# A change to a kernel

A Trainium2 kernel in Tile. Each change is traced through the code before it is run; then its result is given, and at the end why.

## The inputs

From the reference program:

~~~python
D_MODEL = 1024
BATCH = 1
SEQ = 256
DEPTH = 2
CTX_LEN = 256
GRID_W = 64
N_MOD = 9
D_FF = 2816
NA_HEADS = 6
NA_HEAD_DIM = 64
NA_WIDTH = NA_HEADS * NA_HEAD_DIM
NA_WIN_R = 8
NA_WIN_C = 16
SG_GROUPS = 4
SG_GROUP_DIM = 64
SG_WIDTH = SG_GROUPS * SG_GROUP_DIM
SG_CHUNK = 128
RET_HEADS = 6
RET_HEAD_DIM = 64
RET_WIDTH = RET_HEADS * RET_HEAD_DIM
RET_CHUNK = 128
D_MIX = NA_WIDTH + SG_WIDTH + RET_WIDTH
IN_COLS = 3 * NA_WIDTH + 2 * SG_WIDTH + 5 * RET_WIDTH
ROPE_BASE = 10000.0
ROPE_FREQS = RET_HEAD_DIM // 4
RMS_EPS = 1e-6
LN_EPS = 1e-5
kernel_name = 'hybrid_na_gmlp_retention_dit_block'
_first_inputs = setup_inputs
_narrow_inputs = setup_inputs
~~~

The reference program's inputs, by name, type and shape:

~~~text
x: float32 [1, 256, 1024]
c: float32 [1, 1024]
ctx: float32 [1, 256, 1024]
c_ctx: float32 [1024]
ada_w: float32 [2, 1024, 9216]
ada_b: float32 [2, 9216]
norm_w: float32 [2, 3, 1024]
ffn_w1: float32 [2, 2, 1024, 5632]
ffn_w2: float32 [2, 2, 2816, 1024]
mix_w_in: float32 [2, 1024, 3584]
mix_w_out: float32 [2, 1024, 1024]
na_q_norm: float32 [2, 64]
na_k_norm: float32 [2, 64]
na_rpb: float32 [2, 6, 15, 31]
sg_w: float32 [2, 4, 128, 128]
sg_b: float32 [2, 4, 128]
sg_ln_w: float32 [2, 256]
sg_ln_b: float32 [2, 256]
ret_decay_logit: float32 [2, 2, 6]
ret_gn_w: float32 [2, 384]
~~~

## The kernel

This version passes the check below. Parts that the changes do not touch are left out, as marked.

~~~python
from contextlib import ExitStack
import numpy as np
import concourse.bass as bass
import concourse.tile as tile
from concourse import mybir
from concourse._compat import with_exitstack
F32 = mybir.dt.float32
F32R = mybir.dt.float32r
AF = mybir.ActivationFunctionType
ALU = mybir.AluOpType
AX = mybir.AxisListType
PSUM = bass.MemoryType.PSUM
D = 1024
L = 2
T = 256
NT = 2 * T
KT = D // 128
FF = 2816
JH = FF // 128 // 2
NH = 6
HD = 64
# ... lines 22 to 25 left out
LN_EPS = 1e-5
RAW_BUFS = 3
HL_BUFS = 4
# ... lines 29 to 35 stand in the diff
NADEPTH = (3, 2)
KEYS = 2
DEC = ((6, 22), (6, 14))
BACK = (9, 8, 6, 4, 2)
NM = (4, 2)
# ... lines 41 to 47 stand in the diff
class Stream:
    def __init__(self, nc, pool, chunks):
        self.nc, self.pool, self.chunks = nc, pool, chunks
        self.raw, self.parts = {}, {}
        self.high = {}
        self.auto = True
        self.cap = len(chunks)
        self.n_load = self.n_high = self.n_split = self.n_take = 0
    def _load(self):
        i = self.n_load
        ap = self.chunks[i]
        t = self.pool.tile([128, CHUNK], F32, tag="wr", name="wr", bufs=RAW_BUFS)
        self.nc.sync.dma_start(out=t[:, : ap.shape[1]], in_=ap)
        self.raw[i] = t
        self.n_load += 1
    def _high(self):
# ... lines 64 to 66 left out
        h = self.pool.tile([128, CHUNK], F32R, tag="wh", name="wh", bufs=HL_BUFS)
        n = self.chunks[i].shape[1]
# ... lines 69 to 71 left out
    def _split(self):
        i = self.n_split
        n = self.chunks[i].shape[1]
        if self.n_high <= i:
            self._high()
        t, h = self.raw.pop(i), self.high.pop(i)
        lo = self.pool.tile([128, CHUNK], F32R, tag="wl", name="wl", bufs=HL_BUFS)
# ... lines 79 to 81 left out
    def high_to(self, upto):
        while self.n_high < min(upto, self.cap):
            self._high()
    def loads(self, upto):
        if self.auto:
            self.load_to(upto)
    def load_to(self, upto):
        while self.n_load < min(upto, self.cap):
            self._load()
    def prefetch(self, ahead):
        while self.n_split < min(self.n_take + ahead, self.cap):
            self._split()
            self.loads(self.n_split + RAW_BUFS)
    def split_to(self, upto):
        self.prefetch(upto - self.n_take)
    def take(self, ahead=AHEAD):
        while self.n_split <= self.n_take:
            self._split()
        self.loads(self.n_split + RAW_BUFS)
        p = self.parts.pop(self.n_take)
        self.n_take += 1
        self.prefetch(ahead)
        return p
@with_exitstack
def tile_hybrid_dit(ctx: ExitStack, tc: tile.TileContext, t_x, t_c, t_cb, t_ada0, t_ada, t_adab, t_nw, t_w1, t_w2,
                    t_wi, t_wo, t_qkw, t_bias, t_sgw, t_sgb, t_lnwb, t_lg, t_gnw, t_tab, t_id, t_sel, out):
    nc = tc.nc
    V, S, G, PE, SP = nc.vector, nc.scalar, nc.gpsimd, nc.tensor, nc.sync
    const = ctx.enter_context(tc.tile_pool(name="const", bufs=1))
    wpool = ctx.enter_context(tc.tile_pool(name="w", bufs=1))
    act = ctx.enter_context(tc.tile_pool(name="act", bufs=1))
    psum = ctx.enter_context(tc.tile_pool(name="psum", bufs=1, space=PSUM))
# ... lines 114 to 121 left out
    chunks = []
    for l in range(L):
        for f in range(2):
# ... lines 125 to 131 stand in the diff
    ws = Stream(nc, wpool, chunks)
    bg = []
    pace = [0.0, 0.0]
    due = []
    def later(w, fn):
        due.append([w, fn])
        due.sort(key=lambda d: d[0])
    def flush_due():
        while due:
            due.pop(0)[1]()
    def ready(f):
        return getattr(f, "when", lambda: True)()
    def pump(w=1.0):
        for d in due:
            d[0] -= w
        while due and due[0][0] <= 0:
            due.pop(0)[1]()
        pace[1] += w * pace[0]
        while bg and pace[1] >= 1.0 and ready(bg[0]):
            pace[1] -= 1.0
            bg.pop(0)()
        pace[1] = min(pace[1], 1.0)
        if not bg:
            pace[1] = 0.0
    def drain_bg(n=None):
        while bg and (n is None or n > 0):
            bg.pop(0)()
            if n is not None:
                n -= 1
# ... lines 161 to 173 left out
    with tc.manual_schedule():
        xT = act.tile([128, KT, NT], F32, name="xT")
        for h in range(2):
            SP.dma_start(out=xT[:, 4 * h:4 * h + 4, 0:T], in_=t_x[:, 4 * h:4 * h + 4, 0:T])
        cs = const.tile([128, KT, 32], F32, name="cs")
        SP.dma_start(out=cs, in_=t_c)
        ident = const.tile([128, 128], F32, name="ident")
        SP.dma_start(out=ident, in_=t_id)
        sel = const.tile([128, 10], F32, name="sel")
        SP.dma_start(out=sel, in_=t_sel)
        adab = const.tile([128, L, 72], F32, name="adab")
        SP.dma_start(out=adab, in_=t_adab)
# ... lines 186 to 192 stand in the diff
                      ("mf", 128), ("mb", 128), ("g1", 256), ("g2", 256), ("lf", 2), ("lb", 2)):
            off[nm] = slice(o, o + n)
            o += n
        ones = const.tile([128, HD], F32, name="ones")
        V.memset(ones, 1.0)
        mhalf = const.tile([128, 16], F32, name="mhalf")
        V.memset(mhalf, -0.5)
        lg = const.tile([128, 36], F32, name="lg")
        qkw = const.tile([128, L, 2], F32, name="qkw")
        gnw = const.tile([128, L, 3], F32, name="gnw")
        lnwb = const.tile([128, L, 2, 2], F32, name="lnwb")
        hTh = act.tile([128, KT, NT + 2], F32R, name="hTh")
# ... lines 205 to 227 stand in the diff
                mo = mod[l][:, 8 * r:8 * r + 8, 0:n]
                V.tensor_tensor(out=mo, in0=mo, in1=adab[:, l, 8 * r:8 * r + 8].unsqueeze(2).to_broadcast([128, KT, n]),
                                op=ALU.add)
                i, k = divmod(r, 3)
                if k == 1:
                    V.scalar_tensor_tensor(out=amul[l][:, i, :, 0:n], in0=mo, scalar=1.0,
                                           in1=nw[:, l, i, :].unsqueeze(2).to_broadcast([128, KT, n]),
# ... lines 235 to 245 stand in the diff
        class Norm:
            def __init__(self, l, i, s):
                self.l, self.i, self.s = l, i, s
                self.sl = slice(s * T, s * T + T)
                self.n = 0
                self.direct = 0 if (l, i) == (L - 1, 2) else 1
                self.ts, self.last, self.done = {}, [], set()
                self.pend = None
                feeds[l, i, s] = self
            def add(self, m):
                first = self.n == 0
                if first:
                    sq = norm_p.tile([128, T], F32, tag=f"acc{self.s}", name="acc")
                else:
                    sq = norm_p.tile([128, T], F32, tag="t", name="sq", bufs=4)
                S.activation(out=sq, in_=xT[:, m, self.sl], func=AF.Square)
                if first:
                    self.acc = sq
                elif self.n < KT - self.direct:
                    V.tensor_tensor(out=self.acc, in0=self.acc, in1=sq, op=ALU.add)
                else:
                    self.last.append(sq)
                self.n += 1
            def stats(self, bank=a_bank):
                ps = bank("ss")
                for t in range(2):
                    for n, sq in enumerate([self.acc] + self.last):
                        PE.matmul(out=ps[:, t:t + 1], lhsT=sq[:, 128 * t:128 * t + 128], rhs=ones[:, 0:1],
                                  start=n == 0, stop=n == len(self.last))
                v = norm_p.tile([128, 2], F32, tag=f"v{self.s}", name="v")
                V.tensor_scalar(out=v, in0=ps[:, 0:2], scalar1=1.0 / D, scalar2=RMS_EPS, op0=ALU.mult, op1=ALU.add)
                r = norm_p.tile([128, 2], F32, tag=f"r{self.s}", name="r")
# ... lines 278 to 284 left out
            def low(self, kt):
                l, i, s = self.l, self.i, self.s
                V.scalar_tensor_tensor(out=hTl[:, kt, self.sl], in0=self.ts[kt],
                                       scalar=mod[l][:, 24 * i + kt, s:s + 1],
                                       in1=hTh[:, kt, self.sl].bitcast(F32), op0=ALU.add, op1=ALU.subtract)
                self.done.add(kt)
            def settle(self):
                if self.pend is not None:
                    self.low(self.pend)
                    self.pend = None
            def scale(self, kts=range(KT)):
                l, i, s = self.l, self.i, self.s
                for kt in kts:
                    t = self.ts[kt] = norm_p.tile([128, T], F32, tag="t", name="t", bufs=4)
# ... lines 299 to 309 left out
            def raw(self, kt):
                x, a, h = xT[:, kt, self.sl], amul[self.l][:, self.i, kt, self.s:self.s + 1], hTh[:, kt, T:NT]
                S.activation(out=h, in_=x, func=AF.Copy, scale=a)
                V.scalar_tensor_tensor(out=hTl[:, kt, T:NT], in0=x, scalar=a, in1=h.bitcast(F32), op0=ALU.mult,
                                       op1=ALU.subtract)
                self.done.add(kt)
            def raw_shift(self):
                m = mod[self.l][:, 24 * self.i:24 * self.i + KT, self.s:self.s + 1].to_broadcast([128, KT, 2])
                h = hTh[:, :, NT:NT + 2]
                S.copy(out=h, in_=m)
                V.tensor_tensor(out=hTl[:, :, NT:NT + 2], in0=m, in1=h.bitcast(F32), op=ALU.subtract)
# ... lines 321 to 324 left out
        def todo(norms, steps):
            at = ws.n_take
# ... lines 327 to 330 left out
            do = (scale, lambda k: ws.high_to(at + k), lambda k: ws.split_to(at + k))
            return [lambda k=k: do[k // 10](k % 10) for k in steps]
        def hand_over(norms, steps):
            flush_due()
            fs = todo(norms, steps)
# ... lines 336 to 338 left out
            for n, f in enumerate(fs[2:]):
# ... lines 340 to 342 left out
        def residual(l, i, m, ps, c0, streams):
            for s in streams:
# ... lines 345 to 350 left out
        LEAD = {
            "start": [],
            "ffn": ([(c, k) for k in range(3) for c in range(2)] + [(2, k) for k in range(3)] +
                    [(c, 3) for c in range(3)] + [(3, k) for k in range(4)] +
                    [(c, k) for k in range(4, KT) for c in range(4)]),
            "mix": ([(c, k) for k in range(4) for c in range(2)] + [(c, k) for c in (2, 3) for k in range(4)] +
                    [(c, k) for k in range(4, KT) for c in range(4)]),
# ... lines 358 to 374 stand in the diff
                    V.tensor_tensor(out=x[n], in0=hTh[:, k, c].bitcast(F32), in1=hTl[:, k, c].bitcast(F32), op=ALU.add)
                def high(i, n, sign=1.0):
                    S.activation(out=self.th[:, i, k0], in_=x[n], func=AF.Copy, scale=sign)
                def low(i, n, sign=1.0):
                    V.scalar_tensor_tensor(out=self.tl[:, i, k0], in0=x[n], scalar=sign,
                                           in1=self.th[:, i, k0].bitcast(F32), op0=ALU.mult, op1=ALU.subtract)
                def comb(n, p, r, op):
                    V.tensor_tensor(out=x[n], in0=x[p], in1=x[r], op=op)
                def normed(f):
                    f.when = lambda: all(kt in feeds[self.l, 2 * self.f, n].done for kt in range(KT) for n in range(2))
                    return f
                sub = ALU.subtract
                return [normed(lambda: (work(), whole(0, k0, b))), lambda: whole(1, k0, a),
                        lambda: (comb(1, 1, 0, sub), high(0, 1)), lambda: whole(2, k1, b),
                        lambda: low(0, 1), lambda: (comb(0, 2, 0, sub), high(2, 0)),
                        lambda: (comb(2, 2, 1, ALU.add), high(1, 2, -1.0)), lambda: low(2, 0),
                        lambda: whole(0, k1, a), lambda: low(1, 2, -1.0),
                        lambda: (comb(0, 2, 0, sub), high(3, 0)), lambda: low(3, 0)]
            def load(self, j):
                if j >= 2 * JH:
                    return
# ... lines 396 to 402 stand in the diff
                self.raw["q", j] = q
            def add(self, j):
                if j >= 2 * JH:
                    return
                g, u, q = t_w1[self.l, self.f, j, 0], t_w1[self.l, self.f, j, 1], self.raw["q", j]
                G.dma_start(out=q[:, 0:512], in_=u[:, 512:1024], accum_op=ALU.add)
                G.dma_start(out=q[:, 512:1024], in_=g[:, 0:512], accum_op=ALU.add)
            def load_u(self, j):
                if j >= 2 * JH:
                    return
                r = self.raw["u", j] = self.pool.tile([128, 512], F32, tag="ur", name="ur", bufs=1)
                SP.dma_start(out=r, in_=t_w1[self.l, self.f, j, 1][:, 512:1024])
            def high(self, w, j):
                if w == "u":
                    h = self.pool.tile([128, 512], F32R, tag="uh", name="uh", bufs=1)
                else:
                    h = wpool.tile([128, CHUNK], F32R, tag="wh", name="wh", bufs=HL_BUFS)
                S.copy(out=h, in_=self.raw[w, j])
                self.part[w, j] = [h]
            def low(self, w, j):
                h = self.part[w, j][0]
                if w == "u":
                    lo = self.pool.tile([128, 512], F32R, tag="ul", name="ul", bufs=1)
                else:
                    lo = wpool.tile([128, CHUNK], F32R, tag="wl", name="wl", bufs=HL_BUFS)
                V.tensor_tensor(out=lo, in0=self.raw[w, j], in1=h.bitcast(F32), op=ALU.subtract)
                self.part[w, j].append(lo)
            def second(self, j):
                r = self.raw["r", j]
                G.tensor_tensor(out=r[:, 0:512], in0=r[:, 0:512], in1=self.raw["q", j][:, 0:512], op=ALU.add)
            def fourth(self, j):
                r = self.raw["r", j]
                V.tensor_tensor(out=r[:, 512:1024], in0=r[:, 512:1024], in1=r[:, 0:512], op=ALU.add)
            def prepare(self, j):
# ... lines 437 to 443 stand in the diff
                    if t in ("x0", "x1", "c0", "c1"):
                        c = slice(0, T) if t[0] == "x" else slice(T, NT)
# ... lines 446 to 449 left out
                    PE.matmul(out=ps, lhsT=wh[:, cw], rhs=th, start=n == 0, stop=False)
                    PE.matmul(out=ps, lhsT=wh[:, cw], rhs=tl, start=False, stop=False)
# ... lines 452 to 460 stand in the diff
                    return t.rearrange("p (n t) -> p n t", n=2)
                def twice(t):
# ... lines 463 to 485 left out
                for w in "gqru":
                    self.part.pop((w, j))
                    self.raw.pop((w, j), None)
        def ffn(l, f, lead, norms, steps=None, tail=None):
            i = 2 * f
            one = lead == "one"
# ... lines 492 to 503 stand in the diff
                    def gate_raw(j, gs, us):
                        t = [fp.tile([128, T + 2], F32, tag="tr", name="tr", bufs=4) for k in range(2)]
                        for k, ps in enumerate((gs, us)):
                            V.tensor_tensor(out=t[k], in0=ps[:, 0:T + 2], in1=feeds[l, i, 0].rows, op=ALU.mult)
                        sg = fp.tile([128, T], F32, tag="sg", name="sg", bufs=2)
                        S.activation(out=sg, in_=t[0][:, 0:T], func=AF.Silu, bias=t[0][:, T:T + 1])
                        V.scalar_tensor_tensor(out=sg, in0=t[1][:, 0:T], scalar=t[1][:, T:T + 1], in1=sg, op0=ALU.add,
                                               op1=ALU.mult)
                        S.copy(out=aTh[:, j, 0:T], in_=sg)
                        V.tensor_tensor(out=aTl[:, j, 0:T], in0=sg, in1=aTh[:, j, 0:T].bitcast(F32), op=ALU.subtract)
# ... lines 514 to 520 stand in the diff
                    def gated(j, sg, between=None):
                        S.copy(out=aTh[:, j], in_=sg)
                        if between:
                            between()
                        V.tensor_tensor(out=aTl[:, j], in0=sg, in1=aTh[:, j].bitcast(F32), op=ALU.subtract)
                    def up(w, p, a, b, kt):
                        assert all(kt in feeds[l, i, s].done for s in STR[a, b])
                        o = p[:, a:b] if b <= NT else p[:, 0:b - a]
                        product(o, w, 128 * kt, hTh, hTl, (slice(None), kt, slice(a, b)), kt == 0, kt == KT - 1)
                    j0 = 0
                    if half == 0 and not one:
# ... lines 532 to 538 stand in the diff
                            up(w[c], ps[c], a, b, kt)
# ... lines 540 to 546 stand in the diff
                                for kt in range(KT):
                                    for c in (2 * j, 2 * j + 1):
# ... lines 549 to 563 stand in the diff
                        for w, p in ((wg, gs), (wu, us)):
                            for kt in range(KT):
                                up(w, p, a, b, kt)
# ... lines 567 to 605 stand in the diff
                    def down(m, wa, wb, a, b, ps):
                        for kt in range(JH):
                            w, c = (wa, kt) if kt < 6 else (wb, kt - 6)
# ... lines 609 to 625 stand in the diff
                        if half == 1:
                            for s in streams:
                                if s in norms:
# ... lines 629 to 631 left out
                    if split_tail:
                        w = [(ws.take(3), ws.take(2)), (ws.take(1), ws.take(0))]
                        for s in streams:
                            for m in (KT - 2, KT - 1):
# ... lines 636 to 639 left out
                                if s and m < KT - 1:
                                    flush_due()
                                    for f in todo(norms, steps[0]):
                                        f()
                            if s == 0:
                                later(FS, norms[0].stats)
                                later(FS + 2, norms[0].begin)
                                drain_bg()
                            else:
                                hand_over(norms, steps[1])
        class LayerNorm:
            def __init__(self, pool, tag):
                self.pool, self.tag = pool, tag
            def small(self, name):
                return self.pool.tile([128, 8], F32, tag=self.tag + name, name=name, bufs=2)
            def centre(self, src, cen):
                a, b = src.shape[1:3]
# ... lines 657 to 677 left out
        def mixer(l, norms):
            last = l == L - 1
            ctx_out = not last
            with ExitStack() as es:
                mp = es.enter_context(tc.tile_pool(name="mix", bufs=1))
                qkn = mp.tile([128, 4, 768], F32, tag="qg", name="qkn")
                qkT = mp.tile([128, 2, 3, NT], F32, tag="qkT", name="qkT")
                qT, kT = qkT[:, 0], qkT[:, 1]
                vN = mp.tile([128, 4, 384], F32, tag="vN", name="vN")
                rv = mp.tile([128, 4, 384], F32, tag="rv", name="rv")
                yR = mp.tile([128, 4, 384], F32, tag="yR", name="yR")
                biasT = mp.tile([128, 3, 512], F32, tag="prep", name="biasT")
                G.memset(biasT[:, :, 256:512], 0.0)
                btasks = [(p, r) for p in range(3) for r in range(4)]
# ... lines 692 to 697 stand in the diff
                SP.dma_start(out=sgw, in_=t_sgw[l])
                sgb = mp.tile([128, 2, 128], F32, tag="sgb", name="sgb")
                SP.dma_start(out=sgb, in_=t_sgb[l])
                def nat_group(tts, spans, evac, ncol=512, stagger=False):
                    ps = {tt: mm_bank("nat") for tt in tts}
                    per = CHUNK // ncol
# ... lines 704 to 714 left out
                    if stagger:
                        w = []
                        for ci in range(n):
                            w.append(ws.take(1 if ci == 0 else 0))
# ... lines 719 to 721 left out
                        for ci in range(n):
                            for tt in tts[2:]:
                                part(w[ci], ci, tt)
                            ws.prefetch(min(ci + 1, AHEAD))
                    else:
                        for ci in range(n):
                            w = ws.take()
# ... lines 729 to 737 left out
                def qk_norm(tt, part):
# ... lines 739 to 741 left out
                    sq = mp.tile([128, 768], F32, tag="sd", name="sqk", bufs=2)
                    S.activation(out=sq[:, lo:hi], in_=src, func=AF.Square)
                    ss = mp.tile([128, 8], F32, tag="qss", name="qss", bufs=2)
# ... lines 745 to 748 left out
                    r = mp.tile([128, 8], F32, tag="qr", name="qr", bufs=8)
# ... lines 750 to 793 left out
                        sm = mp.tile([128, 2], F32, tag="sum", name="sum", bufs=4)
# ... lines 795 to 810 left out
                        sm = mp.tile([128, 2], F32, tag="sum", name="sum", bufs=4)
# ... lines 812 to 1038 left out
                def ret_ln(p, s):
                    def go():
                        ln = rt["ln", p, s] = LayerNorm(mp, "l")
                        ln.centre(rt["o", s].rearrange("p (t g c) -> p t g c", t=2, c=HD),
                                  mp.tile([128, 8, HD], F32, tag="lcen", name="cen", bufs=2))
# ... lines 1044 to 1090 left out
                def sg_scale(s):
                    def go():
                        cen = rt.pop(("ln", s)).scale()
                        cv = cen.rearrange("p (t g) c -> p t (g c)", t=2)
                        rt["sg", s] = cv
                    return go
                def sg_mix(s):
                    def go():
                        cv = rt["sg", s]
                        ps = a_bank("sg")
# ... lines 1101 to 1140 left out
                drain_bg()
                if last:
                    norms[0].rows = act.tile([128, T + 2], F32, name="rows")
                pace[0] = 0.0
# ... lines 1145 to 1150 stand in the diff
                if last:
                    t = qk_ticks(1, own) + t
                else:
                    for n, f in enumerate(qk_ticks(1, full)):
# ... lines 1155 to 1159 left out
                for f, back in zip((needs(0, ret_queries(0)), ret_decay(1, 0), ret_decay(1, 1), needs(0, ret_keys(0)),
# ... lines 1161 to 1164 left out
                t += [lambda: pace.__setitem__(0, RPACE[l]), ret_decay(2, 0), ret_decay(2, 1), ret_decay(2, 2)]
                bg.extend([ret_weights] + t + ret_ticks())
                pace[0], pace[1] = NPACE[l], 0.0
                nat_group(full, lambda tt: (0, 512), ev2)
                for p in range(3):
                    for which in range(2):
                        w = ws.take()
                        n = T if (last and which == 0) else NT
# ... lines 1173 to 1181 left out
                if last:
                    gvu = mp.tile([128, nt * 1280], F32, tag="qkT", name="gvu")
# ... lines 1184 to 1187 left out
                else:
                    gates = mp.tile([128, nt, 3, 256], F32, tag="qkT", name="gates")
# ... lines 1190 to 1194 left out
                def evs(tt, ps):
                    S.activation(out=rt["v"][:, tt], in_=ps[:, 0:256], func=AF.Gelu_apprx_tanh)
                    if tt % 2:
                        at = 0
                        for f in (sg_norm, sg_var, sg_scale) + ((sg_mix,) if last else ()):
                            at = min(at + 2, len(bg))
                            bg.insert(at, f(tt // 2))
# ... lines 1202 to 1220 left out
                drain_bg()
# ... lines 1222 to 1243 left out
                streams = (0, 1) if ctx_out else (0,)
# ... lines 1245 to 1258 left out
                drain_bg()
# ... lines 1260 to 1298 left out
        def start(fp, ps, up):
# ... lines 1300 to 1302 left out
                    t = blocks[m, r] = fp.tile([128, CHUNK], F32, tag="aw", name="aw0", bufs=ADA_BUFS)
                    SP.dma_start(out=t, in_=t_ada0[m, r])
            def ada(m):
# ... lines 1306 to 1324 left out
            def squares(s):
                n = n0[s]
                acc = []
                for kt in range(KT):
                    sq = fp.tile([128, T], F32, tag="sq0", name="sq0", bufs=8)
                    S.activation(out=sq, in_=xT[:, kt, n.sl], func=AF.Square)
                    if kt < 2:
                        acc.append(sq)
# ... lines 1333 to 1336 left out
            def scale(m, streams=(0, 1)):
                for s in streams:
                    n0[s].scale((m,))
                for s in streams:
                    n0[s].settle()
            ws.auto = False
            ada_load(0)
            ws.load_to(1)
            ada_load(1)
            for m in range(2, 4):
                ws.load_to(m)
# ... lines 1348 to 1353 left out
            rows = ada(0)
# ... lines 1355 to 1358 left out
            w = [ws.take(0)]
            done = [0] * 4
            for m in range(1, KT + 1):
                if m < KT:
                    rows = ada(m)
                if m + 2 < KT:
                    if m > 1:
                        ws.load_to(min(m + 2, 4))
                        ada_load(m + 2)
                elif m == KT - 2:
                    ws.load_to(4 + RAW_BUFS)
                elif m == KT - 1:
                    drain_bg(2)
                if m in (2, 3, 4):
                    w.append(ws.take(0))
                for c in range(len(w)):
                    while done[c] < (m - 1 if c == 3 and m < KT else m):
                        up(w[c], ps[c], 0, NT, done[c])
                        done[c] += 1
                    if m == KT and c < 2:
                        ws.prefetch(c + 1)
                    if c == (len(w) - 1) // 3 and m < KT:
# ... lines 1381 to 1387 stand in the diff
            SP.dma_start(out=qkw, in_=t_qkw)
# ... lines 1389 to 1400 stand in the diff
            V.tensor_scalar(out=w_, in0=u, scalar1=2.0, scalar2=None, op0=ALU.add)
            V.reciprocal(out=w_, in_=w_)
            V.tensor_tensor(out=u, in0=u, in1=w_, op=ALU.mult)
            V.tensor_tensor(out=w_, in0=u, in1=u, op=ALU.mult)
            V.tensor_scalar(out=z, in0=w_, scalar1=1.0 / 17, scalar2=1.0 / 15, op0=ALU.mult, op1=ALU.add)
            for k in (13, 11, 9, 7, 5, 3, 1):
                V.tensor_tensor(out=z, in0=z, in1=w_, op=ALU.mult)
                V.tensor_scalar(out=z, in0=z, scalar1=1.0 / k, scalar2=None, op0=ALU.add)
            V.tensor_tensor(out=z, in0=z, in1=u, op=ALU.mult)
            V.tensor_scalar(out=lg, in0=lg, scalar1=0.0, scalar2=None, op0=ALU.min)
            V.scalar_tensor_tensor(out=lg, in0=z, scalar=-2.0, in1=lg, op0=ALU.mult, op1=ALU.add)
        for l in range(L):
            last = l == L - 1
            n1 = {s: Norm(l, 1, s) for s in range(2)}
# ... lines 1415 to 1421 stand in the diff
                pace[0] = 0.0
# ... lines 1423 to 1430 stand in the diff
                    SP.dma_start(out=out[:, m, :], in_=xT[:, m, 0:T])
                ffn(l, 1, "one", {}, tail=store)
def _tables():
# ... lines 1434 to 1450 left out
    tab = np.concatenate([np.asarray(c, f32) for c in cols], 1)
# ... lines 1452 to 1455 left out
    return tab, sel
def _layout(x, c, ctx, c_ctx, ada_w, ada_b, norm_w, ffn_w1, ffn_w2, mix_w_in, mix_w_out, na_q_norm, na_k_norm,
# ... lines 1458 to 1461 left out
    r["x"] = tok.T.reshape(KT, 128, NT).transpose(1, 0, 2)
# ... lines 1463 to 1466 left out
    r["ada"] = ada_w.reshape(L, D, 9, KT, 128).transpose(0, 2, 3, 4, 1)
    r["cb"] = np.broadcast_to(np.stack([c[0], c_ctx]), (128, 2, D))
    r["ada0"] = ada_w[0, :, :2 * D].reshape(KT, 128, 2, KT, 128).transpose(3, 2, 1, 0, 4).reshape(KT, 2, 128, D)
    r["adab"] = ada_b.reshape(L, 72, 128).transpose(2, 0, 1)
    r["nw"] = norm_w.reshape(L, 3, KT, 128).transpose(3, 0, 1, 2)
    r["w1"] = ffn_w1.reshape(L, 2, KT, 128, 2, 22, 128).transpose(0, 1, 5, 4, 3, 2, 6).reshape(L, 2, 22, 2, 128, D)
    r["w2"] = (ffn_w2.reshape(L, 2, 2, JH, 128, KT, 128).transpose(0, 1, 2, 5, 4, 3, 6)
               .reshape(L, 2, 2, KT, 128, JH * 128))
# ... lines 1475 to 1477 left out
    def nat(m, ncol):
        per = CHUNK // ncol
        g = m.shape[-1] // ncol
        return (m.reshape(L, KT // per, per, 128, g, ncol).transpose(0, 4, 1, 3, 2, 5)
                .reshape(L, -1, 128, CHUNK))
    g = np.stack([gf.reshape(L, D, 3, 128), gb.reshape(L, D, 3, 128)], 3).reshape(L, D, 768)
    tr = np.stack([rq, rk], -2).reshape(L, KT, 128, 2, 3, 128).transpose(0, 4, 3, 2, 1, 5).reshape(L, 6, 128, D)
# ... lines 1485 to 1514 left out
def kernel(**inputs):
# ... lines 1516 to 1522 left out
    for name in _ORDER:
        a = np.ascontiguousarray(laid[name])
        arrays[f"in_{name}_dram"] = a
        args.append(nc.dram_tensor(f"in_{name}_dram", a.shape, _mybir.dt.from_np(a.dtype), kind="ExternalInput").ap())
    args.append(nc.dram_tensor("out_0_dram", (128, KT, T), F32, kind="ExternalOutput").ap())
# ... lines 1528 to 1532 left out
~~~

## The check

Each version is built for the chip and then run in the instruction-level simulator with its race detector on. The run must end, and the outputs must be finite and agree with the reference within bounds. A version can fail by a data race, a semaphore race, a deadlock, NaN or inf, wrong values, a read of memory that it has not written, or a refusal by the build. The simulator fills memory that was never written with NaN and refuses most reads of bytes that still belong to an earlier tile. Tile gives a tile its slot at its first write; tiles of one tag take their slots in the order in which the code first writes them, while other ready work may be reordered; a deadlock over slots is found when the kernel is built. The race detector takes semaphore waits and drains, with what follows from them, as order. Queue order serves between TensorE's matmuls and transposes, except in the row-tile case below; on another engine it does not order a compute instruction's write after an earlier compute instruction's read, whatever the distance. It also counts as data races, when nothing orders them, two engines on one PSUM bank and 32-partition quadrant, reads included; two matmuls from different row tiles of one tiling mode into one bank and quadrant; and two Pool instructions in which different Q7 cores both read or both write the same 16 partitions, the cores being counted from each operand's start partition. A wait on an engine's compute instruction covers its earlier compute instructions. Most reads of SBUF or PSUM bytes last written under another tensor's name are refused, padding included.

## Change 1, to the kernel above

~~~diff
--- before.py
+++ after.py
@@ -29,7 +29,9 @@
 AHEAD = 3
 CHUNK = 1024
 ADA_BUFS = 5
-DIRECT = 4
+DIRECT = {(0, 0): (11, 3), (0, 1): (4, 0), (1, 0): (4, 0)}
+ADA_DOWN = {(0, 0): (18, 28), (0, 1): (28, 28), (1, 0): (28, 28)}
+ADA_UP = (54, 12)
 STAT, OS, FS, SPR = 3, 3.5, 2, 12
 SGT = (12, 40)
 NOPS = ((0, 0), (1, 1))
@@ -41,7 +43,7 @@
 SUMS = 1.0
 GPACE = (0.4, 0.55)
 OPACE = (0.8, 0.8)
-APACE = (0.28, 0.26)
+APACE = 0.34
 NPACE = (0.95, 1.0)
 RPACE = (1.2, 1.4)
 WI = (range(28), (*range(18), 24, 25, *range(18, 24), 26, 27))
@@ -125,7 +127,7 @@
             if f == 1:
                 chunks += [t_wi[l, i] for i in WI[l]] + [t_wo[l, m] for m in range(KT)]
             for half in range(2):
-                for j in range(JH) if (l, f) != (1, 0) else range(DIRECT * (1 - half)):
+                for j in range(DIRECT.get((l, f), (JH, JH))[half]):
                     chunks += [t_w1[l, f, half * JH + j, 0], t_w1[l, f, half * JH + j, 1]]
                 for m in range(KT):
                     chunks += [t_w2[l, f, half, m, :, 0:768], t_w2[l, f, half, m, :, 768:1408]]
@@ -186,7 +188,6 @@
         nw = const.tile([128, L, 3, KT], F32, name="nw")
         SP.dma_start(out=nw, in_=t_nw)
         SP.dma_start(out=xT[:, :, T:NT], in_=t_x[:, :, T:NT])
-        tab = const.tile([128, t_tab.shape[1]], F32, name="tab")
         off = {}
         o = 0
         for nm, n in (("C", 256), ("Sn", 256), ("df", 256), ("db", 256),
@@ -205,23 +206,28 @@
         hTl = act.tile([128, KT, NT + 2], F32R, name="hTl")
         mod = [const.tile([128, 72, 2], F32, name=f"mod{l}") for l in range(L)]
         amul = [const.tile([128, 3, KT, 2], F32, name=f"amul{l}") for l in range(L)]
-        adap = [None]
+        adap = [None, 0]
         cb = const.tile([128, 2, D], F32, name="cb")
-        def ada_steps(l, rounds):
-            todo = [(r, b) for r in rounds for b in range(KT)]
+        ada_todo = [[(r, b) for r in range(2 if l == 0 else 0, 9) for b in range(KT)] for l in range(L)]
+        def ada_steps(l, count):
+            def streams(r):
+                return 1 if l == L - 1 and r > 4 else 2
+            todo = []
+            while ada_todo[l] and sum(streams(r) for r, b in todo) < count:
+                todo.append(ada_todo[l].pop(0))
             tiles = {}
             nload = [0]
             def loads(n):
                 while nload[0] < min(n, len(todo)):
                     r, b = todo[nload[0]]
-                    t = tiles[r, b] = adap[0].tile([128, CHUNK], F32, tag="aw", name="aw", bufs=ADA_BUFS)
+                    t = tiles[r, b] = adap[0].tile([128, CHUNK], F32, tag="aw", name="aw", bufs=adap[1])
                     SP.dma_start(out=t, in_=t_ada[l, r, b])
                     nload[0] += 1
             def step(i, s, n):
-                loads(i + ADA_BUFS)
+                loads(i + adap[1])
                 r, b = todo[i]
                 t = tiles[r, b]
-                junk = adap[0].tile([128, CHUNK], F32, tag="junk", name="junk") if s < n - 1 else t
+                junk = adap[0].tile([128, CHUNK], F32, tag="cu", name="junk", bufs=1) if s < n - 1 else t
                 V.tensor_tensor_reduce(out=junk, in0=t, in1=cb[:, s], scale=1.0, scalar=0.0, op0=ALU.mult, op1=ALU.add,
                                        accum_out=mod[l][:, 8 * r + b, s:s + 1])
             def fin(r, n):
@@ -235,11 +241,12 @@
                                            op0=ALU.add, op1=ALU.mult)
                 elif k == 2 and i != 1:
                     V.tensor_scalar(out=mo, in0=mo, scalar1=0.5, scalar2=None, op0=ALU.mult)
-            out = [lambda: loads(ADA_BUFS)]
-            for a, r in enumerate(rounds):
-                n = 1 if l == L - 1 and r > 4 else 2
-                out += [lambda i=a * KT + b, s=s, n=n: step(i, s, n) for b in range(KT) for s in range(n)]
-                out.append(lambda r=r, n=n: fin(r, n))
+            out = [lambda: loads(adap[1])]
+            for i, (r, b) in enumerate(todo):
+                n = streams(r)
+                out += [lambda i=i, s=s, n=n: step(i, s, n) for s in range(n)]
+                if b == KT - 1:
+                    out.append(lambda r=r, n=n: fin(r, n))
             return out
         norm_p = ctx.enter_context(tc.tile_pool(name="norm", bufs=1))
         feeds = {}
@@ -358,17 +365,17 @@
         }
         STR = {(0, 512): (0, 1), (0, 256): (0,), (256, 512): (1,), (256, 514): (0,)}
         class Seven:
-            def __init__(self, pool, l, f):
-                self.pool, self.l, self.f = pool, l, f
+            def __init__(self, pool, gated, l, f):
+                self.pool, self.gated, self.l, self.f = pool, gated, l, f
                 self.th = pool.tile([128, 4, 4, T], F32R, name="th")
                 self.tl = pool.tile([128, 4, 4, T], F32R, name="tl")
                 self.raw, self.part = {}, {}
             def sums(self, q):
                 x = []
                 def work():
-                    for tag in ("a", "cu", "ur"):
-                        x.append(self.pool.tile([128, NT], F32, tag=tag, name="sum", bufs=1).rearrange(
-                            "p (k t) -> p k t", k=2))
+                    t = self.pool.tile([128, CHUNK], F32, tag="cu", name="sum", bufs=1)
+                    u = self.pool.tile([128, NT], F32, tag="ur", name="sum", bufs=1)
+                    x.extend(v.rearrange("p (k t) -> p k t", k=2) for v in (t[:, 0:NT], t[:, NT:2 * NT], u))
                 a, b = slice(0, T), slice(T, NT)
                 k0, k1 = slice(2 * q, 2 * q + 2), slice(4 + 2 * q, 6 + 2 * q)
                 def whole(n, k, c):
@@ -396,7 +403,7 @@
                 g, u = t_w1[self.l, self.f, j, 0], t_w1[self.l, self.f, j, 1]
                 r = wpool.tile([128, CHUNK], F32, tag="wr", name="wr", bufs=RAW_BUFS)
                 SP.dma_start(out=r, in_=g)
-                q = cb[:, j % 2]
+                q = self.pool.tile([128, CHUNK], F32, tag="aw", name="q", bufs=2)
                 for k in range(2):
                     SP.dma_start(out=q[:, 512 * k:512 * k + 512], in_=u[:, 0:512])
                 self.raw["g", j] = self.raw["r", j] = r
@@ -437,7 +444,7 @@
                 return [lambda: self.high("g", j), lambda: (self.low("g", j), self.second(j)),
                         lambda: self.high("q", j), lambda: self.low("q", j),
                         lambda: (self.fourth(j), self.high("r", j)), lambda: self.high("g", j + 1),
-                        lambda: self.low("r", j)]
+                        lambda: (self.low("r", j), self.load(j + 2))]
             def product(self, ps, w, j, k, t):
                 wh, wl = self.part[w, j]
                 for n in range(4):
@@ -452,9 +459,9 @@
                     PE.matmul(out=ps, lhsT=wl[:, cw], rhs=th, start=False, stop=n == 3)
                     pump(T / 512.0)
             def go(self, j, done, nxt):
-                a = self.pool.tile([128, NT], F32, tag="a", name="a", bufs=1)[:, 0:T]
-                y = self.pool.tile([128, NT], F32, tag="sg", name="sg", bufs=1)
-                w = self.pool.tile([128, NT], F32, tag="cu", name="cu", bufs=1)
+                cu = self.pool.tile([128, CHUNK], F32, tag="cu", name="cu", bufs=1)
+                w, a = cu[:, 0:NT], cu[:, NT:NT + T]
+                y = self.gated.tile([128, NT], F32, tag="sg", name="sg", bufs=1)
                 x, c = slice(0, T), slice(T, NT)
                 b1, ba, bb, bc = mm_bank("p1"), a_bank("p26"), b_bank("p75"), mm_bank("p43")
                 def both(t):
@@ -492,12 +499,23 @@
             span = (T, NT + 2) if one else (0, NT)
             first = [span] if lead == "start" else [(0, T), (T, NT)]
             streams = STR[span]
-            with tc.tile_pool(name="ffn", bufs=1) as fp:
-                adap[0] = fp
-                seven = Seven(fp, l, f) if (l, f) == (1, 0) else None
-                if seven:
-                    caps = [ws.n_take + 2 * DIRECT, ws.n_take + 2 * DIRECT + 2 * KT, len(ws.chunks)]
-                    ws.cap = caps[0]
+            with ExitStack() as es:
+                fp = es.enter_context(tc.tile_pool(name="ffn", bufs=1))
+                seven = None
+                direct = DIRECT.get((l, f), (JH, JH))
+                caps = [ws.n_take + 2 * direct[0], ws.n_take + 2 * sum(direct) + 2 * KT, len(ws.chunks)]
+                caps = [c for c, d in zip(caps, (*direct, 0)) if d < JH]
+                ws.cap = caps.pop(0)
+                def seven_pool():
+                    nonlocal seven
+                    pool = es.enter_context(tc.tile_pool(name="seven", bufs=1))
+                    seven = Seven(pool, fp, l, f)
+                    adap[:] = pool, 2
+                if lead == "start":
+                    ap = tc.tile_pool(name="ada", bufs=1)
+                    adap[:] = ap.__enter__(), ADA_BUFS
+                elif not one:
+                    seven_pool()
                 for half in range(2):
                     aTh = fp.tile([128, JH, NT], F32R, tag="aTh", name="aTh")
                     aTl = fp.tile([128, JH, NT], F32R, tag="aTl", name="aTl")
@@ -514,7 +532,7 @@
                     def gate(j, gs, us):
                         if one:
                             return gate_raw(j, gs, us)
-                        sg = fp.tile([128, NT], F32, tag="sg", name="sg", bufs=1 if seven else 2)
+                        sg = fp.tile([128, NT], F32, tag="sg", name="sg", bufs=1)
                         S.activation(out=sg, in_=gs, func=AF.Silu)
                         V.tensor_tensor(out=sg, in0=sg, in1=us, op=ALU.mult)
                         gated(j, sg)
@@ -532,7 +550,7 @@
                         j0 = 2
                         ps = [mm_bank("g"), mm_bank("u"), mm_bank("g"), mm_bank("u")]
                         a, b = first[0]
-                        w = start(fp, ps, up) if lead == "start" else [ws.take(1), ws.take(0)]
+                        w = start(adap[0], ps, up) if lead == "start" else [ws.take(1), ws.take(0)]
                         for c, kt in LEAD[lead]:
                             if c == len(w):
                                 w.append(ws.take(0))
@@ -540,7 +558,7 @@
                         flush_due()
                         if seven:
                             bg.extend([s for q in range(2) for s in seven.sums(q)])
-                            bg.append(lambda: seven.load_u(DIRECT))
+                            bg.append(lambda: seven.load_u(direct[0]))
                             pace[0], pace[1] = SUMS, 0.0
                         for j in range(2):
                             for a, b in first[1:]:
@@ -549,15 +567,22 @@
                                         up(w[c], ps[c], a, b, kt)
                             gate(j, ps[2 * j], ps[2 * j + 1])
                             ws.prefetch(j + 2)
-                    j1 = DIRECT * (1 - half) if seven else JH
-                    if seven and half == 0:
-                        seven.load(j1)
-                        seven.load(j1 + 1)
-                        bg.extend([lambda: seven.add(j1), lambda: seven.add(j1 + 1)])
-                        first_j = seven.prepare(j1)
+                    j1 = direct[half]
+                    n1 = half * JH + j1
+                    lead_in = 0 < j1 < JH
+                    if half and lead_in:
+                        bg.extend(ada_steps(l, ADA_UP[1]))
+                        pace[0], pace[1] = len(bg) / (2 * KT * (j1 - 2)), 0.0
                     for j in range(j0, j1):
-                        if seven and j == j1 - 1:
-                            bg.extend(first_j)
+                        if lead_in and j == j1 - 2:
+                            if half:
+                                drain_bg()
+                            seven.load(n1)
+                            seven.load(n1 + 1)
+                            bg.extend([lambda: seven.add(n1), lambda: seven.add(n1 + 1)])
+                        if lead_in and j == j1 - 1:
+                            bg.extend(seven.prepare(n1))
+                            pace[0], pace[1] = SUMS, 0.0
                         wg, wu = ws.take(), ws.take(AHEAD - 1)
                         gs, us = mm_bank("g"), mm_bank("u")
                         a, b = span
@@ -567,39 +592,38 @@
                         if j == 0:
                             flush_due()
                         gate(j, gs, us)
-                    if seven:
+                    if lead_in:
                         drain_bg()
-                    for j in range(j1, JH if seven else j1):
+                    for j in range(j1, JH):
                         n = half * JH + j
                         def nxt(slot):
-                            last_j = j == JH - 1
-                            if slot == 1:
+                            left = JH - 1 - j
+                            if slot == 0:
                                 seven.high("u", n)
-                            if slot == 2:
+                                if not left:
+                                    ws.cap = caps.pop(0)
+                                    ws.load_to(ws.n_take + RAW_BUFS - 1)
+                            elif slot == 1:
                                 seven.low("u", n)
                                 seven.load_u(n + 1)
-                            if last_j:
-                                if slot == 0:
-                                    ws.cap = caps[half + 1]
-                                    ws.load_to(ws.n_take + RAW_BUFS - 1)
-                                elif slot in (1, 3, 5):
+                                if left > 1:
+                                    seven.add(n + 2)
+                            if not left:
+                                if slot in (1, 3, 5):
                                     ws.prefetch((slot + 1) // 2)
-                            elif slot == 0:
-                                seven.low("g", n + 1)
-                                seven.second(n + 1)
-                                if j < JH - 2:
-                                    seven.load(n + 2)
                             elif slot == 2:
                                 seven.high("q", n + 1)
                             elif slot == 3:
                                 seven.low("q", n + 1)
-                            elif slot == 4 and j < JH - 2:
-                                seven.add(n + 2)
+                                seven.low("g", n + 1)
+                                seven.second(n + 1)
                             elif slot == 5:
                                 seven.fourth(n + 1)
                                 seven.high("r", n + 1)
+                                if left > 2:
+                                    seven.load(n + 3)
                             elif slot == 6:
-                                if j < JH - 2:
+                                if left > 1:
                                     seven.high("g", n + 2)
                                 seven.low("r", n + 1)
                         seven.go(n, lambda sg, between: gated(j, sg, between), nxt)
@@ -609,17 +633,28 @@
                             product(ps[:, a:b], w, 128 * c, aTh, aTl, (slice(None), kt, slice(a, b)),
                                     kt == 0, kt == JH - 1)
                     split_tail = half == 1 and len(streams) == 2
+                    if not one:
+                        if not seven:
+                            drain_bg()
+                            ap.__exit__(None, None, None)
+                            seven_pool()
+                            bg.extend([s for q in range(2) for s in seven.sums(q)])
+                            bg.append(lambda: seven.load_u(JH + direct[1]))
+                        bg.extend(ada_steps(max(l, f), ADA_DOWN[l, f][half]))
+                        pace[0], pace[1] = len(bg) / (JH * (KT - 3)), 0.0
+                    ahead = half == 0 and direct[1] == 0
                     for m in range(KT - 2 if split_tail else KT):
                         a, b = 0, T * len(streams)
                         wa, wb = ws.take(), ws.take(AHEAD - 1)
                         ps = mm_bank("d")
-                        if seven and half == 0 and m == KT - 3:
+                        if ahead and m == KT - 3:
+                            drain_bg()
                             seven.load(JH)
                             seven.load(JH + 1)
                             seven.add(JH)
                             seven.add(JH + 1)
                         down(m, wa, wb, a, b, ps)
-                        if seven and half == 0 and m >= KT - 2:
+                        if ahead and m >= KT - 2:
                             for s in seven.prepare(JH)[slice(0, 4) if m == KT - 2 else slice(4, 7)]:
                                 s()
                         residual(l, i, m, ps, 0, streams)
@@ -692,6 +727,7 @@
                 def bias_load(i):
                     if i < len(btasks):
                         SP.dma_start(out=biasT[:, i % 3, 0:256], in_=t_bias[l, btasks[i][0], btasks[i][1]])
+                tab = mp.tile([128, t_tab.shape[1]], F32, tag="tab", name="tab")
                 st_bd = mp.tile([128, 2, 2, HD], F32, tag="st", name="st_bd")
                 G.memset(st_bd, 0.0)
                 sgw = mp.tile([128, 4, 128], F32, tag="sgw", name="sgw")
@@ -1145,6 +1181,7 @@
                 nat_group(full, lambda tt: (0, 512), ev0, stagger=True)
                 bg.extend(qk_ticks(0, full))
                 pace[0], pace[1] = GPACE[l], 0.0
+                SP.dma_start(out=tab, in_=t_tab)
                 nat_group(full, lambda tt: (384, 512) if (last and tt >= 2) else (0, 512), ev1)
                 drain_bg()
                 t = na_ticks()
@@ -1381,7 +1418,7 @@
                         modulate(m, rows)
                         scale(m)
             ws.auto = True
-            pace[0], pace[1] = APACE[0], 0.0
+            pace[0], pace[1] = APACE, 0.0
             return w
         def small_inputs():
             SP.dma_start(out=cb, in_=t_cb)
@@ -1389,12 +1426,11 @@
             SP.dma_start(out=gnw, in_=t_gnw)
             SP.dma_start(out=lnwb, in_=t_lnwb)
             SP.dma_start(out=lg, in_=t_lg)
-            SP.dma_start(out=tab, in_=t_tab)
         def prepare():
             V.tensor_scalar(out=qkw[:, :, 0], in0=qkw[:, :, 0], scalar1=HD ** -0.5, scalar2=None, op0=ALU.mult)
-            u = const.tile([128, 36], F32, name="lgu")
-            w_ = const.tile([128, 36], F32, name="lgw")
-            z = const.tile([128, 36], F32, name="lgz")
+            u = norm_p.tile([128, T], F32, tag="t", name="lgu", bufs=4)[:, 0:36]
+            w_ = norm_p.tile([128, T], F32, tag="t", name="lgw", bufs=4)[:, 0:36]
+            z = norm_p.tile([128, T], F32, tag="t", name="lgz", bufs=4)[:, 0:36]
             V.tensor_scalar(out=u, in0=lg, scalar1=-1.0, scalar2=None, op0=ALU.mult)
             V.tensor_tensor(out=u, in0=lg, in1=u, op=ALU.max)
             S.activation(out=u, in_=u, func=AF.Exp, scale=-1.0)
@@ -1415,7 +1451,7 @@
             n2 = {s: Norm(l, 2, s) for s in range(1 if last else 2)}
             n3 = {} if last else {s: Norm(l + 1, 0, s) for s in range(2)}
             if l == 0:
-                bg.extend(ada_steps(0, range(2, 9)))
+                bg.extend(ada_steps(0, ADA_UP[0]))
                 bg.insert(1, small_inputs)
                 bg.insert(2, lambda: S.activation(out=cb, in_=cb, func=AF.Silu))
                 bg.insert(15, prepare)
@@ -1423,8 +1459,6 @@
             ffn(l, 0, "ffn" if l else "start", n1, FFN_TO_MIX)
             mixer(l, n2)
             if l == 0:
-                bg.extend(ada_steps(1, range(9)))
-                pace[0], pace[1] = APACE[1], 0.0
                 ffn(l, 1, "mix", n3, FFN_TO_FFN)
             else:
                 def store(m):
~~~

### Trace

1. Hunks in order.
- `DIRECT` becomes a dict; `ADA_DOWN`, `ADA_UP` are new; `APACE` is scalar. The chunk list follows `DIRECT`.
- `tab` leaves `const`. `adap` holds pool and depth; `ada_steps` takes a count from `ada_todo`; junk moves to tag "cu".
- `Seven` gets a second pool; the sums share one 1024-wide "cu" plus "ur"; `q` moves from `cb` to "aw" (2 slots); `prepare` loads j+2.
- `go`: `w` and `a` share "cu"; `sg` has one slot.
- `ffn`: caps, the "ada" and "seven" pools, lead-in logic, new `nxt` placement, ada work during down.
- `mixer`: `tab` tile and its DMA. `prepare()` scratch moves to norm tag "t".

2. Caps. For (0,0), n_take=0 and direct=(11,3): the list is 22, 28+16=44, len; the filter `d < JH` drops the first. Chunks are 22 up, 16 down, 6 up, then down: 22+16+6=44, the end of the second up part. The `not left` pop then gives len. For (4,0): n+8, n+24, len, matching 8 up, 16 down, 0 up, with one pop per half. For (1,1) only len remains. Closed.

3. Ada counts. Layer 0 has 7×8=56 blocks × 2 = 112 reductions; 54+18+12+28=112. Layer 1 has 40×2+32=112; 28×4=112. A call stops only when the sum reaches the count, and no call ends inside a block: 27, 9, 6, 14 blocks; then 14, 14, 16, 28.
Are rows ready in time? Layer 0's first call covers rounds 2 to 4 and is drained before the first down, which needs gate round 2. Round 5 ends in that down phase. Layer 1 rounds 0 and 1 are blocks 0 to 15: 14 in half 0 of (0,1), two early in half 1, before `norms[0].begin`. Rounds 3 and 4 end at block 39, inside half 0 of (1,0), ahead of that mixer. `fin` is issued with b == 7 in whichever call holds it. Closed.

4. Does "aw" with two slots deadlock? `step(i)` calls `loads(i + 2)`, reaching tile i+1; its slot was tile i-1's, whose readers were emitted earlier. `adap` changes only after `drain_bg()` and `ap.__exit__`, so the late-bound depth is right. The `q` tiles share the tag: `if half: drain_bg()` precedes `seven.load(14)`, and `ahead` drains at m==5 before `seven.load(JH)`. At `j == j1 - 2` in half 0 of the (4,0) cases the pool holds no ada tile yet. Closed.

5. Load and add order. (0,0) half 1: `load(14)`, `load(15)`, adds, `prepare(14)` ending with `load(16)`. q16 takes q14's slot after `high("q")`, `low("q")` and `second`. Raw slots at j=1: chunks 4 and 5 outstanding, r14 in the third, r15 after the split of chunk 4, which the next `ws.take()` emits without needing SP; r16 after chunk 5. In `go(14)`, slot 1 adds 16 and slot 5 loads 17; r17 takes r14's place, already read. Middle: `go(17)` adds 19, loads 20. Last: n=21 has left=0, so no load; 20 has left=1, and slot 6's `high("g", n+2)` is skipped. `load(13)` in (x,0) halves comes at m=7, when stream chunks 14 and 15 are split. `load_u(14)`, from `JH + direct[1]`, matches n1=14. Closed.

6. In-place hazard: `second` overwrites the left half of r, which is also raw g. In slot 3 `low("g")` precedes `second`, and `high("g")` ran in slot 6 of the earlier go, or in `prepare` ahead of the first go. Closed.

7. "wl" order is now g14,q14,r14,q15,g15,r15,q16,g16. Four slots: g16 takes g15's slot at slot 3 of `go(15)`, and before too a low at slot 3 waited only on a g. Can VectorE wait on a product that needs a later VectorE instruction? The q weights must be spent by slot 5 in any case, since `high("r")` takes q's "wh" slot there. Operands of the products (`th`, `tl`, q parts, u parts by slot 1) are all emitted earlier, and the four banks are requested before the products. A cycle needs a VectorE result emitted between slot 3 and g's last product. The product sequence lies in the left-out part of `go`; the printed lines show no such result. Open but small.

8. "cu", one slot: sums q0, sums q1, then junk tiles, then `go`, each sequential in bg. `drain_bg()` stands before the `go` loop, so no sum tile is half-used when `go` writes `cu`. `w` and `a` are disjoint (0:512, 512:768). "ur" passes from sums to `load_u` in the same order. Closed.

9. Space, in bytes, at the seven phase. seven: th+tl 32768, cu 4096, ur+uh+ul 6144, aw 8192 = 51200; ffn: 45056+2048. Sum 98304. Before, at (1,0): 45056+32768+12288=90112, so +8192. Leaving `const`: tab 1796×4=7184, padded 7200, and three 160-byte scratch tiles, 480. Net +512. Visible rest: const 12672, act 49280, w 45056, norm 6272 = 113280; total 211584 against about 208 KiB, per the Trainium skill's SBUF page. That leaves about 1,200 for norm tiles in left-out lines. The earlier version showed 211072 and left about 1,750, so those lines already fit in about 1,750; only about 1,200 to 1,750 would overflow. The mixer is neutral: tab moves in, const shrinks. Not closable from the printed lines.

10. `tab` is written by `SP.dma_start(out=tab, in_=t_tab)` after ev0's group. Who reads earlier? `qk_ticks(0)` is put in bg before it, but as closures; the pump runs them in the ev1 group, after the DMA. ev0's group runs with an empty bg after `drain_bg()`. The retention and attention work is queued later. The body of `qk_norm` is partly left out; the printed part uses no table. Each layer writes its own tile before use.

11. `prepare` takes three of four "t" slots at [128,256], writing and reading 0:36 only. Pace is set only after `start` ends, when norm 0's tiles are settled; norm 1's arrive in half 1. `cb` is no longer overwritten by `q`, which is needed now that ada runs in (1,0).

12. Sums in (0,0) read `hTh`, `hTl` during half 0's down; the next norm overwrites these only after half 1's products. `norms` feeds index (l, 2f), existing for (0,0) and (0,1). Pool nesting: "ada" exits before "seven" enters, and the ExitStack pops seven, then ffn. Closed.

13. Weighing. No certain fault was met. Remaining are the space margin (512 bytes more, about 1,200 left), a possible "wl" cycle, and an unseen early `tab` reader. The riskiest new access is `q` in the two-slot "aw", closed by the drains before each `seven.load`. The forecast is a pass.

Verdict before the run: it passes the check (chance of passing: 70 in 100).

### Result

The version passed the check.

## Why change 1 passed

A near version deadlocked:

~~~text
DeadlockException: Deadlock detected!
Tile wr_1874 (needed by I-1875, InstDMACopy from kernel.py::62) is waiting for a slot of tag 'wr' (without tag= or offset=, a tile's tag is its name) of pool 'w' (bufs=3); all of that tag's slots are held by wr_1820, wr_1860, wr_1865.
If the tiles on a line above must be live at the same time, raise bufs= for their tag or give some of them another tag.
  line 1563, in kernel: with _tile.TileContext(nc) as tc:
~~~

From that version to this one:

~~~diff
--- before.py
+++ after.py
@@ -32,5 +32,5 @@
 DIRECT = {(0, 0): (11, 3), (0, 1): (4, 0), (1, 0): (4, 0)}
 ADA_DOWN = {(0, 0): (18, 28), (0, 1): (28, 28), (1, 0): (28, 28)}
-ADA_UP = (50, 16)
+ADA_UP = (54, 12)
 STAT, OS, FS, SPR = 3, 3.5, 2, 12
 SGT = (12, 40)
@@ -573,13 +573,13 @@
                     if half and lead_in:
                         bg.extend(ada_steps(l, ADA_UP[1]))
-                        pace[0], pace[1] = len(bg) / (2 * KT * (j1 - 1)), 0.0
-                    if lead_in:
-                        seven.load(n1)
-                        seven.load(n1 + 1)
-                        bg.extend([lambda: seven.add(n1), lambda: seven.add(n1 + 1)])
+                        pace[0], pace[1] = len(bg) / (2 * KT * (j1 - 2)), 0.0
                     for j in range(j0, j1):
-                        if lead_in and j == j1 - 1:
+                        if lead_in and j == j1 - 2:
                             if half:
                                 drain_bg()
+                            seven.load(n1)
+                            seven.load(n1 + 1)
+                            bg.extend([lambda: seven.add(n1), lambda: seven.add(n1 + 1)])
+                        if lead_in and j == j1 - 1:
                             bg.extend(seven.prepare(n1))
                             pace[0], pace[1] = SUMS, 0.0
@@ -642,5 +642,5 @@
                             bg.append(lambda: seven.load_u(JH + direct[1]))
                         bg.extend(ada_steps(max(l, f), ADA_DOWN[l, f][half]))
-                        pace[0], pace[1] = len(bg) / (JH * (KT - 2)), 0.0
+                        pace[0], pace[1] = len(bg) / (JH * (KT - 3)), 0.0
                     ahead = half == 0 and direct[1] == 0
                     for m in range(KT - 2 if split_tail else KT):
@@ -649,4 +649,5 @@
                         ps = mm_bank("d")
                         if ahead and m == KT - 3:
+                            drain_bg()
                             seven.load(JH)
                             seven.load(JH + 1)
@@ -654,6 +655,4 @@
                             seven.add(JH + 1)
                         down(m, wa, wb, a, b, ps)
-                        if ahead and m == KT - 2:
-                            drain_bg()
                         if ahead and m >= KT - 2:
                             for s in seven.prepare(JH)[slice(0, 4) if m == KT - 2 else slice(4, 7)]:
~~~

In half 1 of (0,0), ada work and Seven's `q` tiles share the two-slot "aw" tag, and Seven's `r` tiles share the three "wr" slots with the stream. The guard is `if half: drain_bg()` ahead of `seven.load(n1)` at `j == j1 - 2`. By then all ada steps are emitted and all six stream chunks of that half are loaded (cap 44), so no stream load follows r14 and r15 until the cap rises.

The near version called both loads before the loop, with ada steps still in `bg`. Its ids fit: wr_1860 and wr_1865 lie five apart, one tile-and-DMA set of `load`; wr_1820 is likely the third waiting chunk. The first split then emits `_load`, wr_1874. I-1875 waits for wr_1820's split, which comes only with the next trip's take. Pumped ada reductions come before it on VectorE, and their tile loads stand behind I-1875 on SP. Those loads would also need "aw" slots held by q14 and q15, whose last reads, in `prepare` for q14 and in `nxt` of the first `go` for q15, are emitted after the drain. The slot rule comes from the message and the task's statement on Tile; the order comes from the code. The place in (0,0) is likely, since the message does not name it. The build found the deadlock, so no program reached a chip.

The trace in hindsight. Steps 4 and 5 decided it: the drain before `seven.load`, and "chunks 4 and 5 outstanding", so no later stream load. They did not spell out the SP and VectorE cycle. Step 4's "`adap` changes only after `drain_bg()` and `ap.__exit__`" omits the settings at the head of `ffn`, made in (0,0) with ada steps queued but none run. Step 13's "the drains before each `seven.load`" is too wide: at `j == j1 - 2` in half 0 of (0,1) and (1,0) no drain precedes it, and what holds there is step 4's other reason, that the pool has no ada tile yet.

Step 8 is false in "then junk tiles, then `go`": in (0,1) and (1,0), half 0's `go` trips precede the down phase's junk tiles. Its "`drain_bg()` stands before the `go` loop" holds in half 1 there only through the drain at `m == KT - 3`: direct[1] is 0, so `lead_in` is false and the drain right before the loop is skipped.

Step 9's 211584 recounts; its sum omits the printed `rows` tile, 258×4 = 1032 bytes, made later.

The pass settles, for build and simulator, the "wl" doubt of step 7, the space of step 9 and the `tab` reader of step 10; all rested on left-out lines.

To carry over. When prefetched tiles come to share a small tag with paced background work, check that the work is drained before they are loaded, and that no stream load on the same queue still needs their tag's slots before they are read.
